# Adaptive-norm block with gated recurrence, Fourier mixing and routed expert feed-forward

A Trainium2 kernel in Tile, and a series of changes to it. Each change is traced through the code, then its result is given.

The kernel normalises 512 latent and 256 context rows, transposes them on the PE into `xT`, applies adaptive scale and shift, and splits each operand into a high and a low part so that `mm3` forms three matmuls per product. `Segment` objects project the result through column blocks of `w_in`, with weights arriving on `nc.sync` and split on the scalar, vector and Pool engines. A gated recurrence and a Fourier mix follow, interleaved through a `Filler` queue of generators, and then a router with 16 experts. A gated recurrence and a Fourier mix aside, tiles of one tag share the slots of their pool, and Tile places the semaphores; `tc.manual_schedule` encloses several phases, among them the opening loop over `sq.units(n)`.

## The inputs

The reference program's inputs, by name, type and shape:

~~~text
x: float32 [1, 512, 1024]
c: float32 [1, 1024]
ctx: float32 [1, 256, 1024]
c_ctx: float32 [1024]
w_ada: float32 [1, 1024, 6144]
b_ada: float32 [1, 6144]
g_mix: float32 [1, 1024]
w_in: float32 [1, 1024, 3072]
w_fourier: float32 [1, 4, 128, 128]
lb_logits: float32 [2, 2, 512]
g_rec: float32 [1, 512]
w_out: float32 [1, 1024, 1024]
g_ffn: float32 [1, 1024]
w_router: float32 [1, 1024, 16]
w_exp_gate: float32 [1, 16, 1024, 2816]
w_exp_up: float32 [1, 16, 1024, 2816]
w_exp_down: float32 [1, 16, 2816, 1024]
g_final: float32 [1024]
~~~

## The kernel

This version passes the check below. Parts that the changes do not touch are left out, as marked.

~~~python
from contextlib import ExitStack
import numpy as np
import concourse.bass as bass
from concourse import mybir
from concourse._compat import with_exitstack
from concourse.masks import make_identity
F32 = mybir.dt.float32
F32R = mybir.dt.float32r
BF16 = mybir.dt.bfloat16
I32 = mybir.dt.int32
AF = mybir.ActivationFunctionType
ALU = mybir.AluOpType
AX = mybir.AxisListType
PSUM = bass.MemoryType.PSUM
P = 128
S = 512
CT = 256
D = 1024
NK = D // P
NH = 4
NE = 16
CAP = 64
DE = 2816
HALF = DE // 2
EPS = 1e-6
NROW = HALF // P
NSLOT_L = 7
NSLOT_R = 6
ADA_AT = (1, 4)
ADA_END = 5
TURN_AT = (6, 7)
WARM = (44, 0, 4, 0, 0)
TURN = 3.0
TURN1 = 1.3
INIT_AT = 4
CTXF = 3
C_COND = 0
C_BADA = 16
C_GMIX = 64
C_GFFN = 72
C_GREC = 80
C_GFIN = 84
C_VEC = 92
C_WR = 0
C_WF = 128
C_LB = 640
C_MAT = 656
K_CC = 0
K_SC = 128
K_MASK = 256
K_IOTA = 448
K_TRI = 512
K_ALL = 640
NPOS = S // 2 + 1
NEV = S // 4 + 1
def raw(ap, offset, dims):
    return bass.AP(ap.tensor, ap.offset + offset, [list(ap.ap[0])] + [list(d) for d in dims])
@with_exitstack
def hybrid_kernel(ctx: ExitStack, tc, x, ctxt, small, const, pos, w_ada, b_ada, w_in, w_out,
                  wg, wu, wd, out):
    nc = tc.nc
    nv, ns, ng, nt = nc.vector, nc.scalar, nc.gpsimd, nc.tensor
    ALL = slice(None)
    EN = mybir.EngineType
    front = ExitStack()
    ps = ctx.enter_context(tc.tile_pool(name="ps", bufs=1, space=PSUM))
    NB = {"acc": 4, "c": 2, "m": 1, "z": 1}
    def bank(tag, name):
        return ps.tile([P, 512], F32, tag=tag, bufs=NB[tag], name=name)
    pz = ctx.enter_context(tc.tile_pool(name="pz", bufs=1, side="left"))
    pk = tc.alloc_tile_pool(name="pk", bufs=1, side="left")
    p1b = tc.alloc_tile_pool(name="p1b", bufs=1, side="left")
    wst = tc.alloc_tile_pool(name="wst", bufs=1, side="right")
    hl = tc.alloc_tile_pool(name="hl", bufs=1, side="right")
    pc = tc.alloc_tile_pool(name="pc", bufs=1, side="left")
    sm = hl.tile([P, C_VEC], F32, name="sm")
    ns.dma_start(sm, small[:, :C_VEC])
    smm = hl.tile([P, C_MAT], F32, name="smm")
    cst = hl.tile([P, K_ALL], F32, name="cst")
    ident = pz.tile([P, P], F32, name="ident")
    make_identity(nc, ident)
    ones = pz.tile([P, 32], F32, name="ones")
    ng.memset(ones, 1.0)
    mhalf = pz.tile([P, 8], F32, name="mhalf")
    ng.memset(mhalf, -0.5)
    gt2b = pz.tile([P, 512], F32, name="gt2b")
    mask = cst[:, K_MASK:K_MASK + 192].rearrange("p (l t) -> p l t", l=6).bitcast(I32)
    one = ones[:, 0:1]
    def rms_scale(r_out, ss, n, width):
        nv.tensor_scalar(r_out, ss, 1.0 / width, EPS, op0=ALU.mult, op1=ALU.add)
        ng.tensor_tensor(r_out, r_out, mhalf[:, :n], op=ALU.pow)
    xlat = pk.tile([P, 4, D], F32, tag="rows", name="xlat")
    xctx = p1b.tile([P, 2, D], F32, tag="u", name="xctx")
    RB, SB = 4, 4
    def raw_tile(name):
        return wst.tile([P, 2, 512], F32, tag="raw", bufs=RB, name=name)
    def load_seg(col, kk, name):
        w = raw_tile(name)
        nc.sync.dma_start(w, w_in[kk * 256:(kk + 1) * 256, col:col + 512]
                          .rearrange("(a p) f -> p a f", p=P))
        return w
    def split_tile(w, name, low=None):
        wh = wst.tile([P, 2, 512], F32R, tag="wh", bufs=SB, name=f"{name}h")
        wl = wst.tile([P, 2, 512], F32R, tag="wl", bufs=SB, name=f"{name}l")
        ns.copy(wh, w)
        (low or nv).tensor_tensor(wl, w, wh.bitcast(F32), op=ALU.subtract)
        return wh, wl
    def mm3(o, a, b, start, stop):
        nt.matmul(o, lhsT=a[0], rhs=b[0], start=start, stop=False)
        nt.matmul(o, lhsT=a[1], rhs=b[0], start=False, stop=False)
        nt.matmul(o, lhsT=a[0], rhs=b[1], start=False, stop=stop)
    def pick(pair, sl):
        return (pair[0][sl], pair[1][sl])
    for i in range(4):
        nc.sync.dma_start(xlat[:, i, :], x[i * P:(i + 1) * P])
    cs = hl.tile([P, NK, 32], F32, name="cs")
    ng.memset(cs, 0.0)
    cond = sm[:, C_COND:C_COND + 16].rearrange("p (k r) -> p k r", r=2)
    csig = pz.tile([P, NK, 2], F32, name="csig")
# ... lines 120 to 122 left out
    def ada_mm(acc, k, j, w, n):
        nt.matmul(acc[32 * j:32 * j + 32, :n], lhsT=cs[:, k, :], rhs=w,
                  start=(k == 0), stop=(k == NK - 1), tile_position=(0, 32 * j))
    a1 = pz.tile([P, 2, NK], F32, name="a1")
    sh1 = pz.tile([P, 2, NK], F32, name="sh1")
    class AdaFirst:
        def __init__(self, n):
            self.n = n
            if n % 2 == 0:
                w = p1b.tile([P, 2, 4, 256], F32, tag="v", name=f"adaw{n}_v")
                self.w = [w[:, 0], w[:, 1]] + [pc.tile([P, 4, 256], F32, tag=f"fctx{d}", name=f"adaw{n}_{d}")
                                               for d in range(2)]
            else:
                self.w = [wst.tile([P, 4, 256], F32, tag="wh" if t % 2 else "wl", bufs=SB, name=f"adaw{n}_{t}")
                          for t in range(4)]
            for t, w in enumerate(self.w):
                k4, a = divmod(t, 2)
                c0 = a * D + n * 256
                nc.sync.dma_start(w, w_ada[k4 * 512:(k4 + 1) * 512, c0:c0 + 256].rearrange("(b p) d -> p b d", p=P))
        def part(self, t):
            if t == 0:
# ... lines 144 to 147 left out
        def finish(self):
            n = self.n
            hs = slice(2 * n, 2 * n + 2)
            row = pc.tile([P, P], F32, tag="gcc", bufs=2, name=f"adar{n}")
            nv.tensor_copy(row, self.acc[:, :P])
            tp = bank("m", f"adaT{n}")
            nt.transpose(tp[:, :P], row, ident)
            src = raw(tp[:], 0, [[1, 2], [32, 4]])
            t = pc.tile([P, 2, 2], F32, tag="adat", bufs=2, name=f"adat{n}")
            nv.tensor_tensor(t, src[:, :, 2:4], bada[:, 8 + 2 * n:10 + 2 * n][:, None].to_broadcast([P, 2, 2]),
                             op=ALU.add)
            nv.scalar_tensor_tensor(a1[:, :, hs], t, 1.0,
                                    sm[:, C_GMIX:C_GMIX + 8][:, None, hs].to_broadcast([P, 2, 2]),
                                    op0=ALU.add, op1=ALU.mult)
            nv.tensor_tensor(sh1[:, :, hs], src[:, :, 0:2], bada[:, hs][:, None].to_broadcast([P, 2, 2]),
                             op=ALU.add)
    fq = p1b.tile([P, NH, 3, S], F32, tag="fq", name="xT_")
    xT = fq.rearrange("p h a s -> p (h a s)").rearrange("p (k n) -> p k n", n=S + CT)
    ssq = pz.tile([P, 6], F32, name="ssq")
    rr = pz.tile([P, 6], F32, name="rr")
    def norm_rows(i, rows):
        junk = p1b.tile([P, D], F32, tag="gg", name=f"junk{i}")
        ns.activation(junk, rows, AF.Square, accum_out=ssq[:, i:i + 1])
        rms_scale(rr[:, i:i + 1], ssq[:, i:i + 1], 1, D)
        nv.tensor_scalar(rows, rows, rr[:, i:i + 1], None, op0=ALU.mult)
    def turn_lat(tp, k, i):
        nt.transpose(tp[:, i * P:(i + 1) * P], xlat[:, i, k * P:(k + 1) * P], ident)
    def evict_lat(tp, k):
        (ns.copy if k % 2 else nv.tensor_copy)(xT[:, k, :S], tp)
    def turn_ctx(k):
        tp = bank("c", f"xTc{k}")
        for a in range(2):
            for i in range(2):
                nt.transpose(tp[:, (2 * a + i) * P:(2 * a + i + 1) * P],
                             xctx[:, i, (k + a) * P:(k + a + 1) * P], ident)
        (ns.copy if k % 4 else nv.tensor_copy)(xT[:, k:k + 2, S:], tp.rearrange("p (a n) -> p a n", a=2))
    hlA = hl.tile([P, 2, 4, S], F32R, name="hlA")
    hl2 = tc.alloc_tile_pool(name="hl2", bufs=1, side="right")
    hlB = hl2.tile([P, 2, 4, S], F32R, name="hlB")
    def lat(k, sl=ALL):
        t = hlB if k < 4 else hlA
        return (t[:, 0, k % 4, sl], t[:, 1, k % 4, sl])
    hctx = (pc.tile([P, NK, CT], F32R, name="hctx_h"), pc.tile([P, NK, CT], F32R, name="hctx_l"))
    mods = pc.tile([P, 4, S], F32, tag="adaacc", name="mods")
    def modulate(k, r, between=None):
        src = xT[:, k, :S] if r == 0 else xT[:, k, S:]
        hi, lo = lat(k) if r == 0 else pick(hctx, (ALL, k))
        ns.activation(hi, src, AF.Identity, bias=sh1[:, r, k:k + 1], scale=a1[:, r, k:k + 1])
        m = mods[:, k % 4, :S if r == 0 else CT]
        nv.tensor_scalar(m, src, a1[:, r, k:k + 1], sh1[:, r, k:k + 1], op0=ALU.mult, op1=ALU.add)
        if between:
            between()
        nv.tensor_tensor(lo, m, hi.bitcast(F32), op=ALU.subtract)
    class Segment:
        def __init__(self, name, col, rows, with_ctx, low=None):
            self.name, self.col, self.rows, self.with_ctx = name, col, rows, with_ctx
            self.al, self.low = None, low
            self.loaded = {}
            self.parts = {}
            self.ahead, self.follow = False, None
        def split(self, kk, a, high=None, low=None):
            if kk not in self.loaded:
                self.load(kk)
            if a == 0:
                self.parts[kk] = [wst.tile([P, 2, 512], F32R, tag=t, bufs=SB, name=f"{self.name}{kk}{t}")
# ... lines 213 to 215 left out
            if low:
                low.tensor_tensor(wl[:, a], w[:, a], wh[:, a].bitcast(F32), op=ALU.subtract)
                return
            ng.tensor_tensor(wl[:, a], w[:, a], wh[:, a].bitcast(F32), op=ALU.subtract)
        def load(self, kk):
            self.loaded[kk] = load_seg(self.col, kk, f"{self.name}{kk}r")
        def units(self, kk):
            if self.al is None:
                self.al = [bank("acc", f"{self.name}_l{i}") for i in range(4)]
                self.ac = [bank("c", f"{self.name}_c{i}") for i in range(2)] if self.with_ctx else []
            if kk in self.parts:
                w2 = self.parts.pop(kk)
            else:
                if kk not in self.loaded:
                    self.load(kk)
                w2 = split_tile(self.loaded.pop(kk), f"{self.name}{kk}", self.low)
            for a in range(2):
                k = 2 * kk + a
                if self.ahead and kk + 1 < 4:
                    self.split(kk + 1, a)
                elif self.ahead and self.follow:
                    self.follow.split(0, a)
                st, sp = k == 0, k == NK - 1
                w = pick(w2, (ALL, a))
                for i in range(4):
                    cb = slice(i * P, (i + 1) * P)
                    if self.rows:
                        mm3(self.al[i], lat(k, cb), w, st, sp)
                    else:
                        mm3(self.al[i], pick(w, (ALL, cb)), lat(k), st, sp)
                    yield
                if self.with_ctx and self.rows:
                    for i in range(2):
                        mm3(self.ac[i], pick(hctx, (ALL, k, slice(i * P, (i + 1) * P))), w, st, sp)
                        yield
                elif self.with_ctx:
                    for i in range(4):
                        cb = slice(i * P, (i + 1) * P)
                        mm3(self.ac[i // 2][:, (i % 2) * CT:(i % 2 + 1) * CT],
                            pick(w, (ALL, cb)), pick(hctx, (ALL, k)),
                            st and i % 2 == 0, sp and i % 2 == 1)
                        if i % 2:
                            yield
        def step(self, kk):
            for _ in self.units(kk):
                pass
    class AdaGroup:
        def __init__(self, g):
            self.g, self.acc = g, None
        def step(self, k):
            g = self.g
            if self.acc is None:
                self.acc = pc.tile([P, 2, D], F32, tag="adaacc", name=f"adaacc{g}")
            w = (adabuf[0][:, 0:2], adabuf[0][:, 2:4], adabuf[1])[k % 3]
            nc.sync.dma_start(w, w_ada[k * P:(k + 1) * P, g * 2048:(g + 1) * 2048]
                              .rearrange("p (a d) -> p a d", a=2))
            for a in range(2):
# ... lines 273 to 277 left out
        def finish(self):
            g = self.g
            brow = pc.tile([P, 512], F32, tag="gcc", bufs=2, name=f"brow{g}")
            ng.memset(brow, 0.0)
            for j in range(4):
                c0 = g * 2048 + j * 512
                ng.dma_start(brow[32 * j:32 * j + 1, :], b_ada[:, c0:c0 + 512])
            row = pc.tile([P, 512], F32, tag="gcc", bufs=2, name=f"adag{g}")
            acc = bank("z", f"ada{g}")
            for j in range(4):
                nt.matmul(acc[32 * j:32 * j + 32], lhsT=ones, rhs=self.acc[:, j // 2, (j % 2) * 512:(j % 2 + 1) * 512],
                          start=True, stop=True, tile_position=(0, 32 * j))
            nv.tensor_tensor(row, acc, brow, op=ALU.add)
            tp = bank("m", f"adagT{g}")
            for i in range(4):
                nt.transpose(tp[:, i * P:(i + 1) * P], row[:, i * P:(i + 1) * P], ident)
            return row, raw(tp[:], 0, [[32, 4], [P, 4]])
    sq = Segment("q", 512, False, False)
    sff = Segment("ff", 1536, False, True)
    sfb = Segment("fb", 2048, False, True)
    sv = Segment("v", 1024, True, True)
    sg = Segment("g", 2560, False, False, ng)
    su = Segment("u", 0, False, False, ng)
    opening = ExitStack()
    opening.enter_context(tc.manual_schedule(engines={EN.PE, EN.DVE, EN.Activation, EN.Pool, EN.SP}))
    idle = bank("z", "idle")
    def active(n):
        for _ in range(n):
            nt.transpose(idle[:, :P], ident, ident)
# ... lines 307 to 323 left out
    for n in range(4):
        for k in (2 * n, 2 * n + 1):
            if n == 0:
                modulate(k, 0, lambda: sq.split(0, k, nv.tensor_copy, nv if k == 0 else ng))
            else:
                modulate(k, 0)
        for k in turned:
            evict_lat(turned[k], k)
        turned = {}
        if n < 3:
            ada = AdaFirst(n + 1)
            if n < 2:
                sq.load(n + 2)
        if n == 2:
            for i in range(2):
                nc.sync.dma_start(xctx[:, i, :], ctxt[i * P:(i + 1) * P])
            nc.sync.dma_start(smm, small[:, C_VEC:])
            nc.sync.dma_start(cst, const)
        for m, _ in enumerate(sq.units(n)):
            if n < 3 and m < 2:
                sq.split(n + 1, m)
            if n < 3 and m in ADA_AT:
                ada.part(ADA_AT.index(m))
            if n < 2 and m in TURN_AT:
                k = 4 + 2 * n + TURN_AT.index(m)
                turned[k] = bank("c", f"xTp{k}")
                for i in range(4):
                    turn_lat(turned[k], k, i)
            if n < 3 and m == ADA_END:
                ada.finish()
            if n == 3 and m == 0:
                for i in range(2):
                    norm_rows(4 + i, xctx[:, i, :])
    for k in range(0, NK, 2):
        turn_ctx(k)
    opening.close()
    lbl = smm[:, C_LB:C_LB + 16].rearrange("p (l q) -> p l q", l=2)
    lb = pz.tile([P, 2, NH], F32, name="lb")
    omlb = pz.tile([P, 2, NH], F32, name="omlb")
    lbt = pz.tile([P, 2, 8], F32, name="lbt")
    lbm = pz.tile([P, 8], F32, name="lbm")
    nv.tensor_tensor(lbm, lbl[:, 0, :], lbl[:, 1, :], op=ALU.max)
    nv.tensor_tensor(lbt, lbl, lbm[:, None, :].to_broadcast([P, 2, 8]), op=ALU.subtract)
    ns.activation(lbt, lbt, AF.Exp)
    nv.tensor_tensor(lbm, lbt[:, 0, :], lbt[:, 1, :], op=ALU.add)
    nv.reciprocal(lbm, lbm)
    nv.tensor_tensor(lb.rearrange("p a h -> p (a h)"), lbt[:, 0, :], lbm, op=ALU.mult)
    nv.tensor_scalar(omlb, lb, -1.0, 1.0, op0=ALU.mult, op1=ALU.add)
    for k in range(NK):
        modulate(k, 1)
    fq = p1b.tile([P, NH, 3, S], F32, tag="fq", name="fq")
    for i in range(NH):
        ns.activation(fq[:, i, 2, :], sq.al[i], AF.Sigmoid)
        nv.tensor_tensor(fq[:, i, 2, :], sq.al[i], fq[:, i, 2, :], op=ALU.mult)
    v_all = p1b.tile([P, 4, 512], F32, tag="v", name="v")
    v_lat = [v_all[:, i] for i in range(4)]
    s0 = p1b.tile([P, 2, NH, P], F32, name="s0")
    v_ctx = [pc.tile([P, 512], F32, name=f"vc{i}") for i in range(2)]
    fctx = [pc.tile([P, NH, CT], F32, tag=f"fctx{d}", name=f"fctx{d}") for d in range(2)]
# ... lines 383 to 389 left out
    def gates_lat(d, seg, i):
        ns.activation(fq[:, i, d, :], seg.al[i], AF.Sigmoid)
        nv.tensor_scalar(fq[:, i, d, :], fq[:, i, d, :], omlb[:, d, i:i + 1], lb[:, d, i:i + 1],
                         op0=ALU.mult, op1=ALU.add)
    zero = pc.tile([P, CT], F32, name="zero")
    ng.memset(zero, 0.0)
    def ctx_states(d):
        gs = []
        for b in range(2):
            g = pc.tile([P, 2, CT], F32, tag="gcc", bufs=2, name=f"gcc{d}_{b}")
            ng.memset(g[:, :, CT - 1:CT] if d == 0 else g[:, :, 0:1], 1.0)
            for a in range(2):
                f = fctx[d][:, 2 * b + a, :]
# ... lines 403 to 407 left out
        for b in range(2):
# ... lines 409 to 412 left out
            kt = pc.tile([P, 4, P], F32, tag="kct", name=f"kct{d}_{b}")
# ... lines 414 to 424 left out
    adabuf = (pk.tile([P, 4, D], F32, tag="rows", name="adabuf0"),
              p1b.tile([P, 2, D], F32, tag="gg", name="adabuf1"))
    ag1, ag2 = AdaGroup(1), AdaGroup(2)
    for kk in range(4):
        sv.step(kk)
        ag1.step(2 * kk)
        ag1.step(2 * kk + 1)
    for i in range(4):
        ns.copy(v_lat[i], sv.al[i])
    for i in range(2):
        ns.copy(v_ctx[i], sv.ac[i])
    gt1b = hl.tile([P, D], F32, name="gt1b")
    arow1, atp = ag1.finish()
    sh2 = pz.tile([P, NK], F32, name="sh2")
# ... lines 439 to 443 left out
    for kk in range(4):
        sff.step(kk)
        ag2.step(2 * kk)
        ag2.step(2 * kk + 1)
    gates_ctx(0, sff)
    for i in range(NH):
        gates_lat(0, sff, i)
    arow2, atp = ag2.finish()
    a2 = pz.tile([P, NK], F32, name="a2")
# ... lines 453 to 461 left out
    for kk in range(4):
        for n, _ in enumerate(sfb.units(kk)):
            if kk > 0 and n % 8 == 4:
                next(cst0, None)
    for _ in cst0:
        pass
    for i in range(2):
        gates_lat(1, sfb, i)
    gates_ctx(1, sfb)
    for i in range(2, NH):
        gates_lat(1, sfb, i)
    class Filler:
        def __init__(self):
            self.q = []
            self.due = []
            self.new = []
        def add(self, name, gen):
            self.q.append((name, gen))
        def post(self, fn):
            self.new.append(fn)
        def flush(self):
            for fn in self.due:
                fn()
            self.due, self.new = self.new, []
        def take(self, n):
# ... lines 487 to 497 left out
            return c
        def until(self, name):
            while any(nm == name for nm, _ in self.q):
                self.take(1)
# ... lines 502 to 505 left out
    gg = p1b.tile([P, NH, S], F32, tag="gg", name="gg")
    front.enter_context(tc.manual_schedule(engines={EN.PE, EN.DVE, EN.Activation, EN.Pool}))
    fill = Filler()
    early = pz.tile([P, 1], F32, name="early")
    ns.activation(early, fq[:, NH - 1, 1, :1], AF.Silu)
    def gate_out(i):
        ns.activation(gg[:, i, :], sg.al[i], AF.Silu)
# ... lines 513 to 522 left out
    ph = tc.alloc_tile_pool(name="ph", bufs=1, side="left", reuse_waits="tile")
    mr = pk.tile([P, 2, NH, S], F32R, tag="rows", name="mr")
    mrh = [mr[:, 0, h, :] for h in range(NH)]
    mrl = [mr[:, 1, h, :] for h in range(NH)]
    HEADS = {}
    INIT = {}
    def head_init(h):
        f, q = fq[:, h, 0:2, :], fq[:, h, 2, :]
        X = ph.tile([P, 4, S], F32, tag="X", bufs=2, name=f"X{h}")
        kms = {}
        def merge(B, g):
            if g == 0:
                kms[B] = ph.tile([P, S], F32, tag="km", bufs=2, name=f"km{h}_{B}")
            ns.copy(kms[B].rearrange("p (n g b) -> p n g b", g=2, b=B)[:, :, g, :],
                    X[:, 3 * g, :].rearrange("p (n g b) -> p n g b", g=2, b=B)[:, :, g, :])
        ks = ph.tile([P, S], F32, tag="ks", bufs=1, name=f"ks{h}")
        Ts = [f]
        n = S // 2
        while n >= 4:
            Ts.append(ph.tile([P, 2, n], F32, tag=f"T{S // n}", bufs=1 if n >= S // 8 else 2, name=f"T{h}_{S // n}"))
            n //= 2
        def decay(i):
            v = Ts[i].rearrange("p s (n g) -> p s n g", g=2)
            (ng if i < 3 else nv).tensor_tensor(Ts[i + 1], v[:, :, :, 0], v[:, :, :, 1], op=ALU.mult)
# ... lines 547 to 560 left out
    def head_scores(h):
        X, ks, kms, merge, Ts, decay = INIT.pop(h)
        f, q = fq[:, h, 0:2, :], fq[:, h, 2, :]
        at = ph.tile([P, 4, P], F32, tag="at", bufs=2, name=f"at{h}")
        dg = ph.tile([P, 4, 32], F32, tag="dg", bufs=2, name=f"dg{h}")
# ... lines 566 to 574 left out
        def take_scores(l, sc):
            if l == 1:
                ns.copy(dg, sc)
            else:
                nv.copy_predicated(dg, mask[:, l][:, None, :].to_broadcast([P, 4, 32]), sc)
        B = 1
        l = 1
        while B < P:
# ... lines 583 to 588 left out
            else:
                sc = bank("c", f"sc{h}_b{B}")
                nq = P // B
                for c in range(4):
                    for qd in range(nq):
# ... lines 594 to 596 left out
                        nt.matmul(sc[B * qd:B * qd + B, B * c:B * c + B],
                                  lhsT=X[:, ksl, t0:t0 + B], rhs=X[:, qsl, tq:tq + B],
                                  start=True, stop=True, tile_position=(0, B * qd))
            n = S // (2 * B)
            XA = X[:, 0:2, :].rearrange("p s (n g b) -> p s n g b", g=2, b=B)[:, :, :, 0, :]
            XB = X[:, 2:4, :].rearrange("p s (n g b) -> p s n g b", g=2, b=B)[:, :, :, 1, :]
# ... lines 603 to 628 left out
    def head_out(h):
        X, T, at = HEADS.pop(h)
        hc = slice(h * P, (h + 1) * P)
        st = ph.tile([P, 2, 3, P], F32, tag="st", name=f"st{h}")
        order = ((0, 1, 2), (3, 2, 1))
        kts = []
        def turn_keys(d):
# ... lines 636 to 638 left out
            kt = ph.tile([P, 3, P], F32, tag="kt", bufs=2, name=f"kt{h}_{d}")
            kts.append(kt)
            fill.post(lambda: ns.copy(kt.rearrange("p a b -> p (a b)"), tp[:, :384]))
        def states(d):
            dp = bank("mz"[d], f"dS{h}_{d}")
            for i, c in enumerate(order[d]):
                nt.matmul(dp[:, i * P:(i + 1) * P], lhsT=kts[d][:, i, :], rhs=v_lat[c][:, hc],
                          start=True, stop=True)
            def update():
                for i, c in enumerate(order[d]):
                    prev = s0[:, d, h, :] if i == 0 else st[:, d, i - 1, :]
                    nv.scalar_tensor_tensor(st[:, d, i, :], prev, T[:, d, c:c + 1],
                                            dp[:, i * P:(i + 1) * P], op0=ALU.mult, op1=ALU.add)
# ... lines 652 to 659 left out
        for c in range(4):
# ... lines 661 to 663 left out
            sb = s0[:, 1, h, :] if c == 3 else st[:, 1, 2 - c, :]
            nt.matmul(oc, lhsT=at[:, c, :], rhs=v_lat[c][:, hc], start=True, stop=False)
            nt.matmul(oc, lhsT=X[:, 2, tk], rhs=sf, start=False, stop=False)
            nt.matmul(oc, lhsT=X[:, 1, tk], rhs=sb, start=False, stop=True)
            if c == 1:
                yield
        y = ph.tile([P, 4, P], F32, tag="y", name=f"y{h}")
        ss = ph.tile([P, 4], F32, tag="oss", name=f"oss{h}")
        rh = ph.tile([P, 4], F32, tag="orr", name=f"orr{h}")
        tmp = ph.tile([P, S], F32, tag="ytmp", name=f"ytmp{h}")
        def squares():
            for c in range(4):
                ns.activation(y[:, c, :], op[:, c * P:(c + 1) * P], AF.Square, accum_out=ss[:, c:c + 1])
        def scaled():
            for c in range(4):
                ns.activation(y[:, c, :], op[:, c * P:(c + 1) * P], AF.Copy, scale=rh[:, c:c + 1])
        def gated():
            nv.scalar_tensor_tensor(tmp, op, sm[:, C_GREC + h:C_GREC + h + 1], gg[:, h, :],
                                    op0=ALU.mult, op1=ALU.mult)
        fill.post(squares)
        yield
        rms_scale(rh, ss, 4, P)
        fill.post(scaled)
        yield
        for c in range(4):
            nt.transpose(op[:, c * P:(c + 1) * P], y[:, c, :], ident)
        fill.post(gated)
        yield
        fill.post(lambda: ns.copy(mrh[h], tmp))
        yield
        (nv if h == NH - 1 else ng).tensor_tensor(mrl[h], tmp, mrh[h].bitcast(F32), op=ALU.subtract)
        yield
    raws, wos = {}, {}
    def load_out(k):
        raws[k] = raw_tile(f"wo{k}r")
        nc.sync.dma_start(raws[k].rearrange("p a f -> p (a f)"), w_out[k * P:(k + 1) * P, :])
    def gate_cols(k, a, eng):
        eng.tensor_tensor(raws[k][:, a], raws[k][:, a], gt1b[:, a * 512:(a + 1) * 512], op=ALU.mult)
    def split_high(k, a):
        if a == 0:
            wos[k] = [wst.tile([P, 2, 512], F32R, tag=t, bufs=SB, name=f"wo{k}{t}") for t in ("wh", "wl")]
        ns.copy(wos[k][0][:, a], raws[k][:, a])
    def split_low(k, a, eng):
        wh, wl = wos[k]
        eng.tensor_tensor(wl[:, a], raws[k][:, a], wh[:, a].bitcast(F32), op=ALU.subtract)
# ... lines 709 to 711 left out
    def out_mm(i, k, hf):
        mm3(oacc[i][hf], pick(mix[k], (ALL, slice(i * P, (i + 1) * P))), pick(wos[k], (ALL, hf)),
            k == 0, k == NK - 1)
    FT = {}
    H = S // 2
    def after_u():
        u_sb = p1b.tile([P, NH, S], F32, tag="u", name="u_sb")
        def wo_step(k, n):
            if n in (0, 2):
                gate_cols(k, n // 2, nv if k < 3 else ng)
            elif n in (3, 5):
                split_high(k, n // 4)
            elif n in (4, 6):
                split_low(k, n // 6, ng)
        for kk in range(4):
            for n, _ in enumerate(su.units(kk)):
                if kk == 3 and n >= 4:
                    fill.post(lambda i=n - 4: ns.copy(u_sb[:, i, :], su.al[i]))
                if kk == 2 and n == 0:
                    hl2.release()
                    FT["pt"] = pt = tc.alloc_tile_pool(name="pt", bufs=1, side="right", reuse_waits="tile")
                    ptab = pt.tile([P, 2, 2, NPOS], F32, name="ptab")
                    nc.sync.dma_start(ptab, pos.rearrange("p (a b n) -> p a b n", a=2, b=2))
                if n == 0:
                    load_out(kk)
# ... lines 737 to 739 left out
        ab = pt.tile([P, 2, 512], F32, name="ab")
        folds, fts, rs, o = {}, {}, {}, {}
        def prep(a):
            pb = bank("acc", f"abp{a}")
            nt.matmul(pb, lhsT=cst[:, K_CC + a * P:K_CC + (a + 1) * P], rhs=smm[:, C_WF:C_WF + 512],
                      start=True, stop=True)
            fill.post(lambda: ns.copy(ab[:, a, :], pb))
        def fold(g, eng):
            u = u_sb[:, g, :]
            fe = pt.tile([P, H], F32, tag="fe", bufs=2, name=f"fe{g}")
            be = pt.tile([P, 2], F32, tag="be", bufs=4, name=f"be{g}")
            ng.memset(fe[:, 0:1], 0.0)
            eng.tensor_tensor(fe[:, 1:], u[:, 1:H], u[:, S - 1:H:-1], op=ALU.add)
            eng.tensor_tensor(u[:, S - 1:H:-1], u[:, 1:H], u[:, S - 1:H:-1], op=ALU.subtract)
# ... lines 754 to 756 left out
        def turned(g):
# ... lines 758 to 761 left out
            fts[g] = pt.tile([P, 4, P], F32, tag="fdt", bufs=2, name=f"fdt{g}")
            fill.post(lambda: ns.copy(fts[g].rearrange("p a b -> p (a b)"), tp))
        def positions(g):
            ft, be = fts[g], folds[g][1]
            rs[g] = r = pt.tile([P, 2, NPOS], F32, tag="pq", bufs=2, name=f"pq{g}")
# ... lines 767 to 773 left out
            def evict():
                ns.activation(r[:, 0, :NEV], pps[0][:, :NEV], AF.Identity, bias=be[:, 0:1])
                ns.activation(r[:, 0, NEV:], pps[0][:, NEV:NPOS], AF.Identity, bias=be[:, 1:2])
                ns.copy(r[:, 1, :], pps[1][:, :NPOS])
            fill.post(evict)
        def channels(g):
            o[g] = []
            for a in (1, 0):
                pp = bank("acc", f"fo{g}_{a}")
                nt.matmul(pp[:, :NPOS], lhsT=ab[:, a, g * P:(g + 1) * P], rhs=rs[g][:, a, :],
                          start=True, stop=True)
                o[g].append(pp)
            fill.post(lambda: ns.copy(rs[g][:, 1, :], o[g][0][:, :NPOS]))
# ... lines 787 to 794 left out
        def out_split(g, low):
            tmp = fts[g].rearrange("p a b -> p (a b)")
            if low:
                ng.tensor_tensor(mf[:, 1, g, :], tmp, mf[:, 0, g, :].bitcast(F32), op=ALU.subtract)
            else:
                ns.copy(mf[:, 0, g, :], tmp)
        def out(i, k):
            for hf in range(2):
                out_mm(i, k, hf)
                yield 0.65
# ... lines 805 to 807 left out
        prep(1)
        fill.post(lambda: fold(1, ng))
        yield -0.43
        for g in (0, 2):
# ... lines 812 to 824 left out
            if g == 0:
                fill.post(lambda: fold(3, ng))
                fill.post(lambda: wo_step(3, 4))
            yield -1.7
# ... lines 829 to 832 left out
            channels(g + 1)
            fill.post(lambda g=g: out_split(g, False))
            yield 0.85
            yield 0
            fill.post(lambda g=g: out_split(g, True))
            fill.post(lambda g=g: out_split(g + 1, False))
            yield 0
            fill.post(lambda g=g: out_split(g + 1, True))
            yield -0.1
        for i in range(2):
# ... lines 843 to 847 left out
    def all_scores():
        for h in range(NH):
            scores = head_scores(h)
            while True:
                for _ in range(2):
                    fill.flush()
                if next(scores, 0) == 0:
                    break
                yield
            OUTS.append(Steps(head_out(h), (0.65, 1.3, 1.3, 1.3, 0, 0.43)))
    class Steps:
        def __init__(self, gen, costs=()):
            self.gen, self.costs, self.n = gen, costs, 0
        def cost(self):
            return self.costs[self.n] if self.n < len(self.costs) else 0
        def step(self):
            self.n += 1
            return next(self.gen, self) is not self
    OUTS, INITS = [], []
    def step_all():
        for lst in (OUTS, INITS):
            for g in list(lst):
                if not g.step():
                    lst.remove(g)
    PE = [0.0]
    def fill_to(t, n=99):
        while PE[0] < t and fill.q and n:
            n -= 1
            c = fill.take(1)
# ... lines 877 to 881 left out
    for n, _ in enumerate(all_scores()):
        PE[0] += 1.1 if n % 7 == 2 else 0.55
        if n % 7 == INIT_AT and n < 21:
            INITS.append(Steps(head_init(n // 7 + 1)))
        for g in OUTS:
# ... lines 887 to 891 left out
    while OUTS:
# ... lines 893 to 900 left out
        PE[0] = max(0.0, PE[0] - TURN1)
    fill.until("u")
    for k in range(4, NK):
        load_out(k)
        for a in range(2):
            gate_cols(k, a, ng)
    front.close()
    front.enter_context(tc.manual_schedule(engines={EN.PE}))
# ... lines 909 to 912 left out
    px = tc.alloc_tile_pool(name="px", bufs=1, side="left", reuse_waits="tile")
    acc_x = px.tile([P, 4, D], F32, name="acc_x")
    wl_pool = tc.alloc_tile_pool(name="wl", bufs=1, side="left", reuse_waits="tile")
    nc.sync.dma_start(acc_x, x.rearrange("(i p) d -> p i d", p=P))
    oacc[3] = [bank("z", "op3_0"), bank("m", "op3_1")]
    for i in (2, 3):
# ... lines 919 to 926 left out
    pq = tc.alloc_tile_pool(name="pq", bufs=1, side="right")
    w2 = pq.tile([P, NK, NE], F32, name="w2")
    nv.tensor_tensor(w2, wr, a2[:, :, None].to_broadcast([P, NK, NE]), op=ALU.mult)
    aff = pz.tile([P, 4, NE], F32, name="aff")
    posm = pz.tile([P, 4, NE], F32, name="posm")
    rr2 = pz.tile([P, 4], F32, name="rr2")
    ss2 = pz.tile([P, 4], F32, name="ss2")
    mx = pz.tile([P, 4], F32, name="mx")
    sme = pz.tile([P, 4], F32, name="sme")
    b16 = pz.tile([P, NE], F32, name="b16")
    tri = pq.tile([P, 2, P], BF16, name="tri")
    nv.tensor_copy(tri[:, 0, :], cst[:, K_TRI:K_TRI + P])
    ng.memset(tri[:, 1, :], 1.0)
    iota = pz.tile([P, CAP], F32, name="iota")
    nv.tensor_copy(iota, cst[:, K_IOTA:K_IOTA + CAP])
    gcol = pz.tile([P, NK], F32, name="gcol")
    nv.tensor_copy(gcol, sm[:, C_GFIN:C_GFIN + NK])
    sh2r = pq.tile([P, NK, P], F32, tag="x2t", bufs=2, name="sh2r")
    ng.tensor_copy(sh2r, sh2[:, :, None].to_broadcast([P, NK, P]))
    cand = [pq.tile([NE, (CAP if i else 0) + P], F32, name=f"cand{i}") for i in range(4)]
    junk2 = pq.tile([P, D], F32, name="junk2")
    ssh = pq.tile([P, 4, 2], F32, name="ssh")
    x2ts = {}
    def finish(i, hf):
        for k in range(4, NK, 2):
            for kk in (k, k + 1):
                out_mm(i, kk, hf)
            if k + 2 < NK:
                yield
        hs = slice(hf * 512, (hf + 1) * 512)
        nv.tensor_tensor(acc_x[:, i, hs], oacc[i][hf], acc_x[:, i, hs], op=ALU.add)
        ns.activation(junk2[:, hs], acc_x[:, i, hs], AF.Square, accum_out=ssh[:, i, hf:hf + 1])
        yield
    def turn_rows(i, hf):
        if hf == 0:
            x2ts[i] = pq.tile([P, NK, P], F32, tag="x2t", bufs=2, name=f"x2t{i}")
        tp = bank("acc" if i < 3 else "c", f"x2tp{i}_{hf}")
        for a in range(4):
            k = 4 * hf + a
            nt.transpose(tp[:, a * P:(a + 1) * P], acc_x[:, i, k * P:(k + 1) * P], ident)
        (nv.tensor_copy if hf and i == 3 else ns.copy)(x2ts[i][:, 4 * hf:4 * hf + 4].rearrange("p a n -> p (a n)"), tp)
    def scale(i):
        r = rr2[:, i:i + 1]
        nv.tensor_scalar(r, ssh[:, i, 0:1], ssh[:, i, 1:2], 1.0 / D, op0=ALU.add, op1=ALU.mult)
        nv.tensor_scalar(r, r, EPS, None, op0=ALU.add)
        ng.tensor_tensor(r, r, mhalf[:, :1], op=ALU.pow)
# ... lines 973 to 982 left out
    def aff_rows(i):
        tp = bank("acc", f"affT{i}")
        nt.transpose(tp[:NE, :P], aff[:, i, :], ident)
        nv.tensor_copy(cand[i][:, CAP if i else 0:], tp[:NE, :P])
    m8 = pq.tile([NE, CAP // 8, 8], F32, name="m8")
# ... lines 988 to 993 left out
    def router_shift():
        bp = bank("acc", "b16p")
        for k in range(NK):
            nt.matmul(bp[:, :NE], lhsT=sh2r[:, k, :], rhs=wr[:, k, :], start=(k == 0), stop=(k == NK - 1))
        ns.copy(b16, bp[:, :NE])
# ... lines 999 to 1019 left out
    xn = pk.tile([P, 4, D], F32, tag="rows", name="xn")
# ... lines 1021 to 1028 left out
    ge = pq.tile([P, 4, NE], F32, name="ge")
    tied = pq.tile([P, 4, 2, NE], BF16, name="tied")
# ... lines 1031 to 1039 left out
    need = pq.tile([P, NE], F32, name="need")
    tie = pq.tile([P, 4, NE], F32, name="tie")
# ... lines 1042 to 1052 left out
    wr_pool = tc.alloc_tile_pool(name="wr", bufs=1, side="right", reuse_waits="tile")
    nslot = NSLOT_L + NSLOT_R
    cnt = [0]
    def slot(name):
        i = cnt[0] % nslot
        cnt[0] += 1
        return (wl_pool if i < NSLOT_L else wr_pool).tile([P, DE], F32, tag=f"w{i}", name=name)
# ... lines 1060 to 1069 left out
    pe = tc.alloc_tile_pool(name="pe", bufs=1, side="right", reuse_waits="tile")
    CH = ((0, 512), (512, 512), (1024, 384))
# ... lines 1072 to 1084 left out
    for e in range(NE):
        fresh = e % 2 == 0
        if fresh:
            oh = pe.tile([P, 4, 2, CAP], F32, tag="oh", name=f"oh{e}")
# ... lines 1089 to 1091 left out
            xst = pe.tile([P, NK, 2, CAP], F32, tag="xst", name=f"xst{e}")
            if e > 0:
                for k in range(NK):
                    gather(xst, oh, e, k)
        def up(w, name, first=False):
            b = [bank("acc", f"{name}{e}_{i}") for i in range(3)]
            if first:
# ... lines 1099 to 1109 left out
        hid = pe.tile([P, HALF], F32, tag="hid", name=f"hid{e}")
# ... lines 1111 to 1115 left out
        ohg = pe.tile([P, 4, 2, CAP], F32, tag="ohg", name=f"ohg{e}")
# ... lines 1117 to 1123 left out
        oht = pe.tile([P, S], F32, tag="oht", name=f"oht{e}")
# ... lines 1125 to 1128 left out
        hidT = pe.tile([P, NROW, P], F32, tag="hidT", name=f"hidT{e}")
# ... lines 1130 to 1155 left out
        ye = pe.tile([P, 512], F32, tag="ye", name=f"ye{e}")
# ... lines 1157 to 1165 left out
    gt2f = pe.tile([P, D], F32, tag="xst", name="gt2f")
# ... lines 1167 to 1170 left out
    gfin = pe.tile([P, HALF], F32, tag="hid", name="gfin")
# ... lines 1172 to 1176 left out
    ssf = pe.tile([P, 4, 5], F32, name="ssf")
    rf = pe.tile([P, 4], F32, name="rf")
    junkf = pe.tile([P, S], F32, tag="ohg", name="junkf")
    wdq = wd[NE - 1].rearrange("(h p r) d -> p h r d", h=2, p=P)
    BLOCKS = ((0, 256), (256, 256), (512, 256), (768, 128), (896, 128))
    def down_last(n):
# ... lines 1183 to 1185 left out
        for ih in range(2):
            if ih % nh == 0:
                t = slot(f"dw{NE - 1}_{n}_{ih}").rearrange("p (h r c) -> p h r c", h=nh, c=w)
            for r0, r1 in ((0, 4), (4, 8), (8, NROW)) if n == 4 else ((0, 6), (6, NROW)):
                nc.sync.dma_start(t[:, ih % nh, r0:r1], wdq[:, ih, r0:r1, c0:c0 + w])
            for r in range(NROW):
                hs = slice(64 * (r % 2), 64 * (r % 2) + 64)
                nt.matmul(db[hs, :w], lhsT=hidT[:, r, 64 * ih:64 * ih + 64], rhs=t[:, ih % nh, r, :],
                          start=(ih == 0 and r < 2), stop=(ih == 1 and r >= NROW - 2),
                          tile_position=(0, 64 * (r % 2)))
            if ih == 0:
                yield db
    def combine_last(n, db):
# ... lines 1199 to 1201 left out
        ye = pe.tile([P, 256], F32, tag="ye", name=f"yq{n}")
        nv.tensor_tensor(ye[:, :w], db[:, :w], gt2f[:, cs_], op=ALU.mult)
        nb = 2 if end else 512 // w
        for b in range(0, 4, nb):
            cb = bank("c", f"cq{n}_{b}")
            for a in range(nb):
                nt.matmul(cb[:, a * w:(a + 1) * w], lhsT=oht[:, (b + a) * P:(b + a + 1) * P], rhs=ye[:, :w],
                          start=True, stop=True)
            xs = acc_x[:, b:b + nb, cs_]
            nv.tensor_tensor(xs, cb[:, :nb * w].rearrange("p (a c) -> p a c", a=nb), xs, op=ALU.add)
            for i in range(b, b + nb):
                ns.activation(junkf[:, :w], acc_x[:, i, cs_], AF.Square, accum_out=ssf[:, i, n:n + 1])
            if not end:
                ng.tensor_tensor(xn[:, b:b + nb, cs_], xs, gfin[:, None, cs_].to_broadcast([P, nb, w]),
                                 op=ALU.mult)
                continue
# ... lines 1218 to 1220 left out
            for i in range(b, b + nb):
# ... lines 1222 to 1226 left out
                nv.scalar_tensor_tensor(xn[:, i, cs_], acc_x[:, i, cs_], r, gfin[:, cs_],
                                        op0=ALU.mult, op1=ALU.mult)
                (ns if i % 2 else nc.sync).dma_start(out[i * P:(i + 1) * P, :], xn[:, i, :])
    front.enter_context(tc.manual_schedule(engines={mybir.EngineType.PE}))
    last = None
# ... lines 1232 to 1246 left out
def _shape_constants():
    m = np.arange(S // 2)[:, None]
    n = np.concatenate([np.arange(0, S // 2 + 1, 2), np.arange(1, S // 2, 2)])[None, :]
    ph = 2.0 * np.pi * ((m * n) % S) / S
    posf = np.stack([np.cos(ph), np.sin(ph)])
    posf[:, 0] = 0.0
    posf = posf.reshape(2, 2, P, NPOS)
    posf[1] = np.concatenate([np.zeros_like(posf[1, 0, :1]), posf[1].reshape(S // 2, NPOS)[:0:-1]]).reshape(2, P, NPOS)
    posf = posf.transpose(2, 0, 1, 3).reshape(P, -1)
    c = np.arange(P)
    ch = 2.0 * np.pi * ((c[:, None] * c[None, :]) % P) / P
    cst = np.zeros((P, K_ALL))
    cst[:, K_CC:K_CC + P] = np.cos(ch) / 256.0
    cst[:, K_SC:K_SC + P] = np.sin(ch) / 256.0
    s = (np.arange(P) % 32)[:, None]
    t = np.arange(32)[None, :]
    xor = s ^ t
    for l in range(6):
        lo = 0 if l == 0 else 1 << (l - 1)
        hi = 1 if l == 0 else 1 << l
        cst[:, K_MASK + 32 * l:K_MASK + 32 * l + 32] = (xor >= lo) & (xor < hi)
    cst[:, K_TRI:K_TRI + P] = c[:, None] <= c[None, :]
    cst[:, K_IOTA:K_IOTA + CAP] = np.arange(1, CAP + 1)[None, :]
    return posf.astype(np.float32), cst.astype(np.float32)
def kernel(**inputs):
# ... lines 1272 to 1274 left out
    a = {k: np.asarray(v) for k, v in inputs.items()}
    cols = lambda t: t.reshape(-1, P).T
    cond = np.stack([a["c"].reshape(NK, P), a["c_ctx"].reshape(NK, P)], -1)
    small = np.concatenate([
        cond.transpose(1, 0, 2).reshape(P, 16),
        cols(a["b_ada"]),
        cols(a["g_mix"]), cols(a["g_ffn"]), cols(a["g_rec"]),
        cols(a["g_final"]),
        a["w_router"].reshape(NK, P, NE).transpose(1, 0, 2).reshape(P, -1),
        a["w_fourier"].reshape(4, P, P).transpose(1, 0, 2).reshape(P, -1),
        cols(a["lb_logits"]),
    ], axis=1)
    posf, cst = _shape_constants()
    ins = {
        "x": a["x"].reshape(S, D), "ctxt": a["ctx"].reshape(CT, D), "small": small,
        "const": cst, "pos": posf,
        "w_ada": a["w_ada"].reshape(D, 6 * D), "b_ada": a["b_ada"].reshape(1, 6 * D),
# ... lines 1292 to 1294 left out
    }
    nc = _bacc.Bacc("TRN2", target_bir_lowering=False, num_devices=1)
    arrays, args = {}, []
    for name, v in ins.items():
        v = np.ascontiguousarray(v)
        arrays[f"in_{name}_dram"] = v
        args.append(nc.dram_tensor(f"in_{name}_dram", v.shape, mybir.dt.from_np(v.dtype),
                                   kind="ExternalInput").ap())
    args.append(nc.dram_tensor("out_0_dram", (S, D), F32, kind="ExternalOutput").ap())
# ... lines 1304 to 1308 left out
~~~

## The check

Each version is built for the chip and then run in the instruction-level simulator with its race detector on. The run must end, and the outputs must be finite and agree with the reference within bounds. A version can fail by a data race (a PSUM bank conflict among them), a semaphore race, a deadlock, NaN or inf, wrong values, a read of memory that it has not written, or a refusal by the build. The simulator fills memory that was never written with NaN and refuses most reads of bytes that still belong to an earlier tile. Tile gives a tile its slot at its first write; tiles of one tag take their slots in the order in which the code first writes them, while other ready work may be reordered; a deadlock over slots is found when the kernel is built.

## Change 1, to the kernel above

~~~diff
--- before.py
+++ after.py
@@ -29,6 +29,9 @@
 ADA_AT = (1, 4)
 ADA_END = 5
 TURN_AT = (6, 7)
+CTX_NORM = (1, 7)
+CTX_TURN = ((2, 2), (2, 4), (3, 1), (3, 3))
+CTX_MOD = ((2, 6), (3, 0), (3, 2), (3, 4))
 WARM = (44, 0, 4, 0, 0)
 TURN = 3.0
 TURN1 = 1.3
@@ -293,9 +296,9 @@
                 nt.transpose(tp[:, i * P:(i + 1) * P], row[:, i * P:(i + 1) * P], ident)
             return row, raw(tp[:], 0, [[32, 4], [P, 4]])
     sq = Segment("q", 512, False, False)
-    sff = Segment("ff", 1536, False, True)
-    sfb = Segment("fb", 2048, False, True)
-    sv = Segment("v", 1024, True, True)
+    sff = Segment("ff", 1536, False, True, ng)
+    sfb = Segment("fb", 2048, False, True, ng)
+    sv = Segment("v", 1024, True, True, ng)
     sg = Segment("g", 2560, False, False, ng)
     su = Segment("u", 0, False, False, ng)
     opening = ExitStack()
@@ -334,9 +337,10 @@
             ada = AdaFirst(n + 1)
             if n < 2:
                 sq.load(n + 2)
+            if n == 1:
+                for i in range(2):
+                    nc.sync.dma_start(xctx[:, i, :], ctxt[i * P:(i + 1) * P])
         if n == 2:
-            for i in range(2):
-                nc.sync.dma_start(xctx[:, i, :], ctxt[i * P:(i + 1) * P])
             nc.sync.dma_start(smm, small[:, C_VEC:])
             nc.sync.dma_start(cst, const)
         for m, _ in enumerate(sq.units(n)):
@@ -351,11 +355,15 @@
                     turn_lat(turned[k], k, i)
             if n < 3 and m == ADA_END:
                 ada.finish()
-            if n == 3 and m == 0:
+            if (n, m) == CTX_NORM:
                 for i in range(2):
                     norm_rows(4 + i, xctx[:, i, :])
-    for k in range(0, NK, 2):
-        turn_ctx(k)
+            if (n, m) in CTX_TURN:
+                turn_ctx(2 * CTX_TURN.index((n, m)))
+            if (n, m) in CTX_MOD:
+                k = 2 * CTX_MOD.index((n, m))
+                modulate(k, 1)
+                modulate(k + 1, 1)
     opening.close()
     lbl = smm[:, C_LB:C_LB + 16].rearrange("p (l q) -> p l q", l=2)
     lb = pz.tile([P, 2, NH], F32, name="lb")
@@ -369,8 +377,6 @@
     nv.reciprocal(lbm, lbm)
     nv.tensor_tensor(lb.rearrange("p a h -> p (a h)"), lbt[:, 0, :], lbm, op=ALU.mult)
     nv.tensor_scalar(omlb, lb, -1.0, 1.0, op0=ALU.mult, op1=ALU.add)
-    for k in range(NK):
-        modulate(k, 1)
     fq = p1b.tile([P, NH, 3, S], F32, tag="fq", name="fq")
     for i in range(NH):
         ns.activation(fq[:, i, 2, :], sq.al[i], AF.Sigmoid)
~~~

The change moves the `xctx` load to `n == 1`, spreads the context normalisation, transposes and modulation over `sq.units`, and passes `ng` to `sff`, `sfb` and `sv`. Two things are to be checked: whether each `modulate(k, 1)` follows the writes of `xT`, `a1` and `sh1` it reads, and whether the two slots of tag `c` serve `turned` and `turn_ctx` without a wait cycle.

`sq.units(n)` yields eight times, so every pair in the new tuples is reached. The loads at `n == 1` precede `norm_rows` at (1, 7), which precedes the first `turn_ctx`. Ahead of these loads on `nc.sync`, `AdaFirst(2)` takes slots whose earlier tiles were used before `modulate(0, 0)`, and `sq.load(3)` takes the fourth of the `RB` = 4 slots, so neither waits for anything behind `norm_rows`. `turn_ctx` for `k` = 0, 2, 4, 6 stands at (2, 2), (2, 4), (3, 1), (3, 3) and copies two chunks each into `xT`. Those chunks are modulated at (2, 6), (3, 0), (3, 2), (3, 4). `finish` at `m == 5` writes both `r` rows of two columns of `a1` and `sh1`. Columns 6 and 7 come last, at (2, 5), and columns 0 and 1 already serve `modulate(0, 0)` and `modulate(1, 0)`. Every read therefore follows its write, and Tile adds the semaphores.

`xTp6` and `xTp7` fill the two banks of tag `c` at (1, 6) and (1, 7), and `evict_lat` empties them before `sq.units(2)`. Each `turn_ctx` copies its bank out before it returns. A wait for a bank thus points only to a copy written earlier, and no circle forms.

Passing `ng` moves the subtraction in `split_tile` to the Pool engine. Its operands are SBUF tiles of `wst`, which that engine can reach.

Verdict: it passes the check.

Result: the version passed the check.

## Change 2, on top of change 1

~~~diff
--- before.py
+++ after.py
@@ -334,6 +334,9 @@
             evict_lat(turned[k], k)
         turned = {}
         if n < 3:
+            if n == 2:
+                for i in range(2):
+                    nc.sync.dma_start(xctx[:, i, :], ctxt[i * P:(i + 1) * P])
             ada = AdaFirst(n + 1)
             if n < 2:
                 sq.load(n + 2)
~~~

The change adds a second pair of loads from `ctxt` into `xctx` at `n == 2`, before `AdaFirst(n + 1)`, keeping the pair at `n == 1`. Two things are to be checked: whether `xctx` holds the rows scaled by `norm_rows` when `turn_ctx` transposes them, and whether the `nc.sync` queue reaches the weight loads of `AdaFirst(3)` before `ada.part` needs them.

The pair at `n == 1` fills `xctx`. At (1, 7) `norm_rows` squares the rows, forms `rr`, and `nv.tensor_scalar(rows, rows, rr[:, i:i + 1], None, op0=ALU.mult)` scales them in place. The added pair at `n == 2` writes the same 2 × 1024 columns on all 128 partitions from `ctxt`, which holds unscaled rows. Tile tracks write after write, so these transfers land after the scaling, and `turn_ctx` at (2, 2) waits for them as their reader. `CTX_NORM` matches only once, so no second scaling follows. All four `turn_ctx` calls transpose raw rows into `xT[:, k:k+2, S:]`, and `modulate(k, 1)` applies only `a1` and `sh1`.

On `nc.sync` the added loads wait for `norm_rows`, whose own inputs are the earlier pair, already ahead on the queue. The loads of `AdaFirst(3)` then go out, and `ada.part` at (2, 1) and (2, 4) waits for them. Nothing closes a circle.

The run ends, but `hctx` lacks the inverse root-mean-square factor. The context products of `sv`, `sff` and `sfb` are taken from unnormalised rows, and the values are wrong.

Verdict: it gives wrong values.

Result: the version gave wrong values.

~~~text
output 0 (1, 512, 1024): relative error 5.145e-01 (under 2e-2 is asked for); farthest at (0, 19, 799): -19.936975479125977 for 7.142453193664551
~~~

## Change 3, to the kernel above

~~~diff
--- before.py
+++ after.py
@@ -331,6 +331,9 @@
             evict_lat(turned[k], k)
         turned = {}
         if n < 3:
+            if n == 2:
+                for i in range(2):
+                    nc.sync.dma_start(xctx[:, i, :], ctxt[i * P:(i + 1) * P])
             ada = AdaFirst(n + 1)
             if n < 2:
                 sq.load(n + 2)
~~~

The change adds a pair of loads from `ctxt` into `xctx` at `n == 2`, before `AdaFirst(n + 1)`, keeping the existing pair after it. Two things are to be checked: whether both writes of `xctx` are complete before `norm_rows` reads and rescales it at `n == 3`, and whether the `nc.sync` queue, with the added transfers, still delivers the weights of `AdaFirst(3)` without a wait cycle.

Both pairs stand at `n == 2` and copy `ctxt[i * P:(i + 1) * P]` into `xctx[:, i, :]`, so the second pair writes the bytes the first already wrote. The Trainium skill's DMA page says that one queue does not order two transfers and that the completion semaphore does. Tile records the write after write and the later read, and sets those waits. `norm_rows` runs at `n == 3`, `m == 0`, after both pairs in the code. Its Square reads fully written rows, and its in-place scaling happens once, with no load behind it. `turn_ctx` follows the loop and reads the scaled rows.

`xctx` is the first tile of tag `u`, so the added pair waits for no release. `AdaFirst(3)` then needs two slots each of `wh` and `wl`, with `SB` = 4. The split of chunk 2 is the one holder still wanted. Chunks 0 and 1 were consumed by `sq.units(0)` and `sq.units(1)`, and the `adaw1` tiles by `ada.part` during `n == 0`. None of those readers waits for `xctx`, so the weights arrive, only behind two more transfers.

Verdict: it passes the check.

Result: the version passed the check.

## Change 4, on top of change 3

~~~diff
--- before.py
+++ after.py
@@ -331,15 +331,13 @@
             evict_lat(turned[k], k)
         turned = {}
         if n < 3:
-            if n == 2:
-                for i in range(2):
-                    nc.sync.dma_start(xctx[:, i, :], ctxt[i * P:(i + 1) * P])
             ada = AdaFirst(n + 1)
             if n < 2:
                 sq.load(n + 2)
+            if n == 1:
+                for i in range(2):
+                    nc.sync.dma_start(xctx[:, i, :], ctxt[i * P:(i + 1) * P])
         if n == 2:
-            for i in range(2):
-                nc.sync.dma_start(xctx[:, i, :], ctxt[i * P:(i + 1) * P])
             nc.sync.dma_start(smm, small[:, C_VEC:])
             nc.sync.dma_start(cst, const)
         for m, _ in enumerate(sq.units(n)):
~~~

The change removes both pairs of `xctx` loads at `n == 2` and issues one pair at `n == 1`, after `AdaFirst(n + 1)` and `sq.load(n + 2)`. Two things are to be checked: whether `xctx` keeps the loaded rows intact until `norm_rows` reads them at `n == 3`, and whether the slot waits of the loads ahead of it on `nc.sync` can all be met.

The single pair fills both halves of `xctx`, 1024 columns each, at `n == 1`. Tag `u` has one slot and its other tile, `u_sb`, is written only in `after_u`. Between the load and `n == 3` no printed line touches `xctx`. `norm_rows` then reads the loaded rows at `m == 0` and scales them once, and the `turn_ctx` loop after `sq.units(3)` reads the scaled rows. Tile's semaphores put each Square behind the transfer of its rows.

Ahead of the pair on `nc.sync` stand `AdaFirst(2)` and `sq.load(3)`. The former takes the single slots of tags `v`, `fctx0` and `fctx1`. `modulate(0, 0)` at `n == 0` reads column 0 of `a1`, which only `finish` with `hs = slice(0, 2)` writes, so the earlier even instance had used its weights by then. `sq.load(3)` brings the fourth chunk of `sq`, and tag `raw` has `RB` = 4 slots, so no release is needed.

The pair itself waits for no slot, being the first in tag `u`. It cannot hold back `AdaFirst(3)`, because its completion depends on no consumer.

Verdict: it passes the check.

Result: the version passed the check.
